# Two-branch pooling and convolution token mixer with gated merge and MLP

A Trainium2 kernel in Tile, and a series of changes to it. Each change is traced through the code, then its result is given.

The kernel processes 2048 tokens in two blocks of 1024, with activations and weights split into a high and a low F32R part and multiplied in three passes on TensorE. Large products run as octets: four weight blocks combined by Winograd's seven-product scheme, with raw blocks in the four "wr" slots and accumulators in PSUM. A main line of octets calls `bg()` after each product, and lanes of generators (convolution, pooling, norms, weight preparation) advance there by `yield` steps. `behind()` ties background instructions to main-line marks, and Tile orders all data through tile dependencies and slot releases. Intermediates such as `vd`, `ud`, `mxd` and `wpd` are kept in DRAM tiles and loaded back by the stage that consumes them.

## The inputs

The reference program's inputs, by name, type and shape:

~~~text
x: float32 [1, 2048, 1024]
norm_mix_pre: float32 [1, 1024]
w_in: float32 [1, 1024, 3584]
pool_w: float32 [1, 4, 128, 128]
pool_scale: float32 [1, 512]
w_pool_out: float32 [1, 512, 1024]
conv_w: float32 [1, 31, 512]
conv_b: float32 [1, 512]
conv_ln_g: float32 [1, 512]
conv_ln_b: float32 [1, 512]
w_conv_out: float32 [1, 512, 1024]
w_o: float32 [1, 1024, 1024]
norm_mix_post: float32 [1, 1024]
norm_mlp_pre: float32 [1, 1024]
w_up: float32 [1, 1024, 4096]
w_down: float32 [1, 4096, 1024]
norm_mlp_post: float32 [1, 1024]
~~~

## The kernel

This version passes the check below. Parts that the changes do not touch are left out, as marked.

~~~python
from contextlib import ExitStack, contextmanager, nullcontext
import concourse.bass as bass
import concourse.tile as tile
from concourse import mybir
from concourse._compat import with_exitstack
from concourse.masks import make_identity
F32 = mybir.dt.float32
F32R = mybir.dt.float32r
I32 = mybir.dt.int32
AF = mybir.ActivationFunctionType
ALU = mybir.AluOpType
NOSYNC = mybir.DependencyInfo(mybir.DependencyClass.NoSync, mybir.DependencyReason.SCHED_ONLY)
P = 128
D = 1024
SEQ = 2048
T = 512
TB = 1024
NB = SEQ // TB
DC = D // P
CPS = DC // 2
CW = 512
CC = CW // P
TAPS = 31
DFF = 4096
SLABS = DFF // D
WINDOWS = (2, 4, 8, 16)
HALO = 16
EPS = 1e-6
AHEAD = 260
URGENT = 1500
SQ = 2.0**-24
MAGIC = float(0x5F3759DF)
C_PRE = 0
C_PSC = 8
C_CB = 12
C_LG = 16
C_LB = 20
C_POST = 24
C_MPRE = 32
C_MPOST = 40
C_CNT = 48
C_CW = C_CNT + 4 * HALO
NCONST = C_CW + CC * TAPS
GLU, POOL, GA, GB = (((4, 2), (5, 3)), ((0, 1),), ((6, 8), (7, 9)), ((10, 12), (11, 13)))
IN_OCTS = GLU + POOL + GA + GB
START = ((0, 1), (0, 2), (1, 2), (1, 1), (0, 5), (0, 6), (0, 3), (0, 7))
START += ((1, 6), (0, 4), (1, 5), (1, 7), (1, 3), (1, 4))
ORDER = (1, 2, 6, 5, 7, 3, 4)
IDLE = (7, 5)
def f32(ap):
    return ap.bitcast(F32)
@with_exitstack
def block_kernel(
    ctx: ExitStack,
    tc: tile.TileContext,
    xt: bass.AP,
    w_in: bass.AP,
    w_pool: bass.AP,
    w_po: bass.AP,
    w_co: bass.AP,
    w_o: bass.AP,
# ... lines 62 to 65 left out
):
    nc = tc.nc
    def pool(name, bufs, stack=ctx, **kw):
        return stack.enter_context(tc.tile_pool(name=name, bufs=bufs, **kw))
    PS = dict(space=bass.MemoryType.PSUM)
    p_const = pool("const", 1)
    p_dram = pool("dram", 1, space=bass.MemoryType.DRAM)
    p_sm = pool("psm", 2)
    p_wr = pool("pwr", 4)
    p_ws = pool("pws", 2)
    p_wh = pool("pwh", 3)
    p_wl = pool("pwl", 3)
# ... lines 78 to 83 left out
    def mk(pl, tag, dt=F32, shape=(P, TB)):
        return pl.tile(list(shape), dt, tag=tag, name=nm(tag))
    def dram(tag, shape=(P, TB), dt=F32):
        return p_dram.tile(list(shape), dt, tag=nm(tag), name=nm(tag))
    def two(ap):
        return ap.rearrange("p (c t) -> p c t", c=2)
    def per_token(ap):
        return ap.unsqueeze(1).to_broadcast([P, 2, T])
    def add(o, a, b):
        return nc.vector.tensor_tensor(o, a, b, op=ALU.add)
    def sub(o, a, b):
        return nc.vector.tensor_tensor(o, a, b, op=ALU.subtract)
    def mul(o, a, b):
        return nc.vector.tensor_tensor(o, a, b, op=ALU.mult)
    def load(o, src):
        return nc.sync.dma_start(o, src)
    def aside(o, src):
        return nc.gpsimd.dma_start(o, src)
    def store(o, src):
        return nc.scalar.dma_start(o, src)
# ... lines 104 to 107 left out
    def ordered(i):
        to = marks.get(mybir.EngineType.PE)
        if to is not None:
            tc.add_manual_dep(i.ins, to.name, NOSYNC, reason="main line")
        return i
    class InOrder:
# ... lines 114 to 116 left out
        def skip(self):
            self.at = len(nc.cur_bb.bb.instructions)
        def __call__(self):
            for i in nc.cur_bb.bb.instructions[self.at :]:
                if i.engine in self.engines:
                    if i.engine in self.last:
                        tc.add_manual_dep(i, self.last[i.engine].name, NOSYNC, reason="in order")
# ... lines 124 to 126 left out
    def behind():
        traced = nc.cur_bb.bb.instructions
        last, at = traced[-1], dict(marks)
        yield
        start = next(k for k in reversed(range(len(traced))) if traced[k] is last) + 1
        for i in traced[start:]:
            to = at.get(i.engine, at.get(mybir.EngineType.PE))
            if to is not None:
                tc.add_manual_dep(i, to.name, NOSYNC, reason="background")
    cst = p_const.tile([P, NCONST], F32, tag="cst", name="cst")
    ident = p_const.tile([P, P], F32R, tag="ident", name="ident")
    ones = p_const.tile([P, P], F32R, tag="ones", name="ones")
    nc.gpsimd.memset(f32(ones), 1.0)
    inv_d = p_const.tile([P, 1], F32, tag="invd", name="inv_d")
    nc.gpsimd.memset(inv_d, 1.0 / D)
    inv_c = p_const.tile([P, 1], F32, tag="invc", name="inv_c")
    nc.gpsimd.memset(inv_c, 1.0 / CW)
    vd = [dram("vd", (P, TAPS - 1 + SEQ)) for _ in range(CC)]
    ud = [dram("ud", (P, HALO + SEQ)) for _ in range(CC)]
    def clear_halos():
        zero = mk(p_ws, "ws")[:, : TAPS - 1]
        nc.gpsimd.memset(zero, 0.0)
        for c in range(CC):
            aside(vd[c][:, : TAPS - 1], zero)
            aside(ud[c][:, :HALO], zero[:, :HALO])
# ... lines 152 to 159 left out
    fd, lod = {}, {}
    def col(i):
        return cst[:, i : i + 1]
    def split(src, pl, tag):
        hi = mk(pl, tag, F32R)
        lo = mk(pl, tag, F32R)
        nc.scalar.copy(hi, src)
        sub(lo, src, f32(hi))
        return hi, lo
    def split_w(src, n=TB, low=None, home=None):
        hi = mk(*(home or (p_wh, "wh")), F32R)
        lo = mk(*(home or (p_wl, "wl")), F32R)
# ... lines 172 to 177 left out
    ahead = [AHEAD]
    def load_w(src, key):
        with tc.high_priority(offset=ahead[0]):
            raw = mk(p_wr, "wr")
            load(raw, src)
            known = kept.get((key, "low"))
            w = split_w(raw) if known is None else None
            if key is None:
                return w
        if w is None:
            with tc.high_priority(offset=260):
                w = split_w(raw, low=known)
        if known is None:
            kept[key, "low"] = dram("kept")
            later.append((kept[key, "low"], f32(w[1])))
        return w
# ... lines 194 to 199 left out
    def passes(n):
        order = [(0, k, p) for k in range(n - 1) for p in (0, 1)]
        order += [(1, k, 0) for k in range(n - 1)]
        return order + [(0, n - 1, 0), (0, n - 1, 1), (1, n - 1, 0)]
    def matmuls(ps, w, at, rhs, start=True, stop=True, main=True):
        order = passes(len(rhs))
        for n, (wp, k, xp) in enumerate(order):
            i = nc.tensor.matmul(
                ps,
                w[wp][:, (at + k) * P : (at + k + 1) * P],
                rhs[k][xp],
                start=start and n == 0,
                stop=stop and n == len(order) - 1,
                skip_group_check=True,
            )
            if main and n == 0:
                ordered(i)
        return i
    def psum(lab):
        return ps_mm.tile([P, TB], F32, tag="mm", name=nm(lab))
# ... lines 220 to 235 left out
        def get(q):
            if q not in raw:
                raw[q] = mk(p_wr, "wr")
                load(raw[q], src[q])
            return raw[q]
# ... lines 241 to 286 left out
    def token_parts(ops, raw, pl, tag, tmp, order=(1, 2, 5, 6, 3, 7, 4)):
# ... lines 288 to 291 left out
        J = (0, 1)
        B = [(0, 0), (1, 0)], [(0, 1), (1, 1)], [(2, 0), (3, 0)], [(2, 1), (3, 1)]
# ... lines 294 to 327 left out
        def need(self, i):
            while len(self.ops.get(i, ())) < 2:
                next(self.gen)
            return self.ops[i]
    class Octet:
# ... lines 333 to 343 left out
        def prepare(self, i):
            self.w[i] = self.weight(i)
        def run(self, i, then, bg):
            w, cells = self.w.pop(i, None) or self.weight(i), self.parts.need(i)
            if then is not None:
                self.parts.need(then)
            acc = {1: "x", 2: "z", 6: "x", 5: "y", 7: "x", 3: "y", 4: "x"}[i]
            if i in (1, 2, 5):
                self.ps[acc] = psum(self.lab)
            ps = self.ps[acc]
            product(ps, w, cells, start=i in (1, 2, 5), stop=i in (2, 3, 4))
            flush()
            if i == 1:
                self.s1 = self.held(ps)
                if self.s2 is not None:
                    self.sink(0, 0, self.s2, self.s1)
            elif i == 2 and self.s1 is None:
                self.s2 = self.held(ps)
            elif i == 2:
                self.sink(0, 0, ps, self.s1)
            elif i == 6:
                self.s6 = self.held(ps)
            elif i == 5:
                self.s5 = self.held(ps)
            elif i == 7:
                self.sink(1, 1, ps, self.s5)
            elif i == 3:
                self.sink(0, 1, ps, self.s6)
            else:
                self.sink(1, 0, ps, None)
            bg()
    LOOK, NORM = (4, 4, 4, 2, 2, 2, 2, 2, 2), (0, 1)
    class Plain:
# ... lines 377 to 379 left out
        def get(self, q):
            self.raw[q] = mk(p_wr, "wr")
            load(self.raw[q], self.src[q])
# ... lines 383 to 385 left out
        def weight(self, m, t, k):
# ... lines 387 to 392 left out
            if not t:
                kept[self.key, (1, 2, "21", 4)[q], "low"] = o = dram("kept")
                aside(o, f32(w[1]))
            return w
        def prepare(self, *job):
            self.w[job] = self.weight(*job)
        def run(self, job, then, bg):
            m, t, k = job
            w = self.w.pop(job, None) or self.weight(*job)
            cells = self.parts.need(self.part(job))
            if then is not None:
                self.parts.need(then)
            if k == 0:
                self.ps = psum(self.lab)
            product(self.ps, w, cells, start=k == 0, stop=k == 1)
            flush()
            bg()
            if k and t:
                self.sink(m, t, self.ps, None)
            elif k:
                self.block[m] = tr()
                mark(nc.scalar.copy(self.block[m], self.ps))
        def norm(self, m):
            o = self.block[m]
            mul(two(o), two(o), per_token(r0[0]))
            self.sink(m, 0, o, None)
    def run_first(o, p, bg, dve):
        jobs = [(o, (m, 1, k)) for m in (0, 1) for k in (0, 1)]
        jobs += [(p, i) for i in (5, 6, 3, 7, 4)]
        for n, (u, i) in enumerate(jobs[:-1]):
            v, j = jobs[min(n + LOOK[n], len(jobs) - 1)]
            u.run(i, v.part(j) if v is o else j, bg)
            if n in NORM:
                dve.skip()
                o.norm(NORM.index(n))
                dve()
    def run_octets(octets, bg, left=None):
        jobs = [(octets[k], i) for k, i in START]
        jobs += [(o, i) for o in octets[2:] for i in ORDER]
        if left is not None:
            jobs.insert(1, (left, 4))
        for n, (o, i) in enumerate(jobs):
            o.run(i, jobs[min(n + (2 if n > 3 else 1), len(jobs) - 1)][1], bg)
            if (o, i) == (octets[1], 1):
                o.raw.clear()
    G = T // P
    def small(tag, n, dt=F32):
        return mk(p_sm, tag, dt, (P, 2 * G))[:, :n]
    def root_acc(st, ss, inv_n, at=0, start=None, stop=True):
        for g in range(G):
            nc.tensor.matmul(
                st[:, at + g : at + g + 1], ss[:, g * P : (g + 1) * P], inv_n,
                start=start is None or (start and g == 0), stop=stop, skip_group_check=True,
            )
    def root_psum():
        return mk(ps_rb, "rb", F32, (P, T))
    def idle(n, tile, to=None):
        for k in range(n):
# ... lines 451 to 454 left out
            if to is not None and k == 0:
                tc.add_manual_dep(i, to.name, NOSYNC, reason="in order")
        return tile
    def root_pe(*ss, inv_n):
        st = root_psum()
        for t, s in enumerate(ss):
            root_acc(st, s, inv_n, t * G)
        return st[:, : len(ss) * G]
    def root_dve(st, q=None):
# ... lines 464 to 496 left out
        return y
    def root_short(a, scale):
        n = a.shape[1]
        def sm(tag, dt=F32):
# ... lines 501 to 534 left out
    def spread_whole(y):
# ... lines 536 to 541 left out
        return rb
    def spread_pe(dg, w=None, order=False):
        rb = mk(ps_rb, "rb", F32, (P, T))
        if isinstance(dg, tuple):
# ... lines 546 to 563 left out
    def spread_steps(y, tmp, lag, got):
        halves = range(y.shape[1] // G)
        dgs = [spread_dve(y[:, t * G : (t + 1) * G], tmp) for t in halves]
        yield lag
        for t in halves:
            got(t, spread_pe(dgs[t]))
# ... lines 570 to 573 left out
    class Squares:
        def __init__(self, tmp):
            self.tmp, self.ss = tmp, None
        def add(self, src, scale=1.0, own=False):
            sq = src if own else mk(*self.tmp)
            nc.scalar.activation(sq, src, AF.Square, scale=scale)
            if self.ss is None:
                self.ss = sq
            else:
                add(self.ss, self.ss, sq)
        def total(self):
            o = self.ss[:, :T]
            add(o, o, self.ss[:, T:])
            return o
    def none():
        pass
# ... lines 590 to 596 left out
    BIG, TR = (p_big, "big"), (p_tr, "tr")
    W = HALO + TB
    def tr(dt=F32):
        return mk(*TR, dt)
    nc.scalar.activation(small("s1", G), f32(ones)[:, :G], AF.Sigmoid)
# ... lines 602 to 604 left out
    def window(n=TB):
        return mk(p_v, "v", F32, (P, n))
    ORDER_X = tuple((c, t) for t in (0, 1) for c in (0, 1, 2, 3))
# ... lines 608 to 613 left out
        def get(c, t):
            if (c, t) not in kept:
                kept[c, t] = make(c, t)
            return kept[c, t]
# ... lines 618 to 683 left out
    def in_stats(b):
        r = mk(p_ss, "r", F32, (P, W))[:, :TB]
        for t in (0, 1):
            sq = Squares(TR)
            for c in range(CPS):
                x = tr()
                load(x, xt[b, c, t])
                yield 1
                sq.add(x)
            yield 1
            ss = sq.total()
            yield 3
            def got(_, rb):
                nc.scalar.copy(r[:, t * T : (t + 1) * T], rb)
            yield from inv_rms_steps([ss], inv_d, TR, 4, got)
        r_in[b] = r
    def input_parts(b, ops):
        x = load_x(b, {})
        r = r_in[b]
        def make(c, t):
            gained(x[c, t], x[c, t], C_PRE, c)
            mul(two(x[c, t]), two(x[c, t]), per_token(r[:, t * T : (t + 1) * T]))
            return x[c, t]
        yield from token_parts(ops, lazily(make), *BIG, TR)
# ... lines 708 to 714 left out
        def one(u):
            sg = {}
            def sink(m, t, ps, s):
                g = block_out(ps, s)
                if m == 0:
                    sg[t] = g if s is not None else tr()
                    mark(nc.scalar.activation(sg[t], g, AF.Sigmoid))
                else:
                    sg[t, 1] = g
                if t in sg and (t, 1) in sg:
                    o = sg[t]
                    mul(o, o, sg[t, 1])
                    for i in (0, 1):
                        at = TAPS - 1 + b * TB + t * T
                        load(vd[2 * u + i][:, at : at + T], o[:, i * T : (i + 1) * T])
            if u == 0 and b == 0:
                return Plain(w_in[0], ("glu", 0), parts, sink, "glu")
            return Octet(w_in, u, b, parts, sink, "glu", "sums")
        return [one(0), one(1)]
    def pool_in(b, parts):
        def sink(m, t, ps, s):
            o = block_out(ps, s)
            if o is ps:
                o = tr()
                mark(nc.scalar.copy(o, ps))
            for i in (0, 1):
                at = HALO + b * TB + t * T
                load(ud[2 * m + i][:, at : at + T], o[:, i * T : (i + 1) * T])
        return [Octet(w_in, 2, b, parts, sink, "pool", "sums")]
    def gate(b, parts, at, to, lab, keep):
        def one(u):
            def sink(m, t, ps, s):
                g = block_out(ps, s)
                o = tr() if g is ps else g
                mark(nc.scalar.activation(o, g, AF.Sigmoid))
                store(to[b, u + 2 * m, t], o)
            return Octet(w_in, at + u, b, parts, sink, lab, keep)
        return [one(0), one(1)]
    sums, done = {}, set()
    def conv_steps(b, groups, ahead=True):
        def get(c):
            v = window(TAPS - 1 + TB)
            load(v, vd[c][:, b * TB : b * TB + TAPS - 1 + TB])
            return v
        v = None
        for c in groups:
            if v is None:
                v = get(c)
                yield 1
            nv = None
            acc = mk(p_y, "y")
            for k in range(TAPS):
                wk = col(C_CW + c * TAPS + k)
                if k == 0:
                    nc.vector.tensor_scalar(
                        acc, v[:, :TB], wk, col(C_CB + c), op0=ALU.mult, op1=ALU.add
                    )
                else:
                    nc.vector.scalar_tensor_tensor(
                        acc, v[:, k : k + TB], wk, acc, op0=ALU.mult, op1=ALU.add
                    )
                if ahead and k == 15 and c != groups[-1]:
                    nv = get(c + 1)
                yield
            v = nv
            if c == 0:
                sums[b] = mk(p_ss, "sm")
                nc.vector.tensor_copy(sums[b], acc)
            else:
                add(sums[b], sums[b], acc)
            load(yd[b, c, 0], acc)
            yield
    def norm_steps(b, lag):
# ... lines 788 to 805 left out
        for c in range(CC):
# ... lines 807 to 809 left out
            load(yd[b, c, 0], y[c])
            sq = ss if c == 0 else tr()
            nc.scalar.activation(sq, y[c], AF.Square)
            if c % 2:
# ... lines 814 to 817 left out
        r = mk(p_ss, "r", F32, (P, W))[:, :TB]
        halves = [ss[:, t * T : (t + 1) * T] for t in (0, 1)]
        def got(t, rb):
            nc.scalar.copy(r[:, t * T : (t + 1) * T], rb)
        yield from inv_rms_steps(halves, inv_c, TR, lag, got)
        prefetch(0)
        yield 1
        sg = {}
        for c in range(CC + 1):
            if c < CC:
                if c + 1 < CC:
                    prefetch(c + 1)
                mul(y[c], y[c], r)
                sg[c] = tr()
                nc.scalar.activation(
                    sg[c], y[c], AF.Sigmoid, scale=col(C_LG + c), bias=col(C_LB + c)
                )
                nc.scalar.activation(
                    y[c], y[c], AF.Identity, scale=col(C_LG + c), bias=col(C_LB + c)
                )
            if c:
                mul(y[c - 1], y[c - 1], sg[c - 1])
                load(zd[b, c - 1, 0], y[c - 1])
            yield 1
    pw = [p_pw.tile([P, CW], F32R, tag=f"pw{i}", name=f"pw{i}") for i in (0, 1)]
    wpd = [dram("wpd") for _ in range(CPS)]
    def pool_weight():
        raw = mk(p_wr, "wr")[:, :CW]
        load(raw, w_pool)
        yield 2
        for g in range(CC):
            at = slice(g * P, (g + 1) * P)
            nc.scalar.activation(raw[:, at], raw[:, at], AF.Copy, scale=col(C_PSC + g))
        nc.scalar.copy(pw[0], raw)
        sub(pw[1], raw, f32(pw[0]))
        yield
    def pool_weights():
        def get(g):
            t = tr()
            load(t, w_po[g])
            return t
        t = get(0)
        yield 2
        for g in range(CC):
            w = split(t, *TR)
            if g + 1 < CC:
                t = get(g + 1)
            yield 2
            ps = psum("mix")
            for h in (0, 1):
                h = slice(h * T, (h + 1) * T)
                matmuls(ps[:, h], pw, g, [tuple(p[:, h] for p in w)], main=False)
            o = tr()
            nc.scalar.copy(o, ps)
            yield 1
            for c in range(CPS):
                aside(
                    wpd[c].rearrange("p (q k m) -> p q k m", q=2, k=CC)[:, :, g],
                    o[:, 2 * c * P : 2 * (c + 1) * P].rearrange("p (q m) -> p q m", q=2),
                )
            yield
    def pool_steps(b, alone):
        def get(g):
            s, u = window(W), tr()
            load(s, ud[g][:, b * TB : b * TB + W])
            load(u, ud[g][:, HALO + b * TB : HALO + b * TB + TB])
            return s, u
        s, u = get(0)
        yield 1
        for g in range(CC):
            w, m = WINDOWS[g], 1
            while m < w:
                lo = HALO - (w - 2 * m)
                s2 = window(W) if alone or m in (2, 8) else mk(p_ss, "r", F32, (P, W))
                add(s2[:, lo:], s[:, lo:], s[:, lo - m : W - m])
                s, m = s2, 2 * m
                yield
            if b == 0:
                mul(
                    s[:, HALO : HALO + w],
                    s[:, HALO : HALO + w],
                    cst[:, C_CNT + g * HALO : C_CNT + g * HALO + w],
                )
            nc.vector.scalar_tensor_tensor(
                u, s[:, HALO:], 1.0 / w, u, op0=ALU.mult, op1=ALU.subtract
            )
            if g + 1 == CC:
                done.add(("windows", b))
            yield 1
            load(mxd[b, g, 0], u)
            if g + 1 < CC:
                s, u = get(g + 1)
            yield 2
    def cell_of(d, homes):
        hi, lo = (mk(*home, F32R) for home in homes)
        load(f32(lo), d)
        return hi, lo
    def parted(hi, lo):
        nc.scalar.copy(hi, f32(lo))
        sub(lo, f32(lo), f32(hi))
        return hi, lo
    def fetch(d, b):
        with tc.high_priority(offset=60):
            cells = [cell_of(d[b, c, 0], (BIG, BIG)) for c in range(CC)]
            return [parted(*c) for c in cells]
    def fetch_spread(d, b):
        homes = [BIG] * CC + [(p_ws, "ws")] * 2 + [TR] * 2
        cells = [cell_of(d[b, c, 0], (homes[c], homes[CC + c])) for c in range(CC)]
        return [parted(*c) for c in cells]
    def half(cells, t):
        return [tuple(p[:, t * T : (t + 1) * T] for p in hl) for hl in cells]
    def ahead_by_one(keys, fetch_one, n=1):
        coming = []
        for i, k in enumerate(keys):
            while len(coming) <= n and i + len(coming) < len(keys):
                coming.append(fetch_one(keys[i + len(coming)]))
            yield k, coming.pop(0)
    def branch_a(b, mixed, bg):
        def gate_of(k):
            sg = tr()
            with tc.high_priority(offset=150) if b else nullcontext():
                load(sg, sad[(b, *k)])
            return sg
        keys = [(c, t) for c in range(CPS) for t in (0, 1)]
        for (c, t), sg in ahead_by_one(keys, gate_of, 2):
            if t == 0:
                w = load_w(wpd[c], ("po", c))
            ps = psum("A")
            for q in (0, 1):
                i = matmuls(ps[:, q * T : (q + 1) * T], w, CC * q, half(mixed, t))
            mark(i)
            flush()
            with tc.high_priority(offset=URGENT):
                mark(mul(sg, ps, sg))
            load(mad[b, c, t], sg)
            bg()
    def merge(b, bg, made=none):
        z = fetch(zd, b)
        merged = {}
        def gate_of(k):
            sg, ma = tr(), tr()
            with tc.high_priority(offset=100) if b else nullcontext():
                load(sg, sbd[(b, *k)])
                load(ma, mad[(b, *k)])
            return sg, ma
        keys = [(c, t) for c in range(CPS) for t in (0, 1)]
        for (c, t), (sg, ma) in ahead_by_one(keys, gate_of, 1 + b):
            if t == 0:
                w = load_w(w_co[c], ("co", c))
            ps = psum("B")
            for q in (0, 1):
                i = matmuls(ps[:, q * T : (q + 1) * T], w, CC * q, half(z, t))
            mark(i)
            flush()
# ... lines 972 to 976 left out
            else:
                add(sg, sg, ma)
                merged[c, t] = split(sg, *BIG)
            bg()
        return merged
    q2, floors = {}, {}
    def out_proj(b, merged, halves, bg, made, early=none):
# ... lines 984 to 992 left out
        for ts in halves:
            sq = {t: Squares(TR) for t in ts}
            for c in range(CPS):
                ws = [load_w(w_o[c % 2, 2 * (c // 2) + i], ("wo", c, i)) for i in (0, 1)]
                for t in ts:
                    ps = psum("wo")
                    for i in (0, 1):
                        for k in (0, 1):
                            i_mm = matmuls(
                                ps[:, i * T : (i + 1) * T], ws[k], 4 * i,
                                cell_rhs([merged[2 * k + j, t] for j in (0, 1)]),
                                start=k == 0, stop=k == 1,
# ... lines 1005 to 1009 left out
                    gained(o[c, t], ps, C_POST, c)
                    bg()
                    if (c, t) == (1, 1):
                        early()
                    if chain is not None:
                        with behind():
                            if next(chain, 0) == 0 and c >= 2:
                                made(raw, 2)
            for t in ts:
                for c in range(CPS):
                    x[c, t] = mk(*BIG)
                    aside(x[c, t], xt[b, c, t])
            def roots(ts=ts, sq=sq):
                def got(k, rb):
                    rbs[ts[k]] = rb
                with tc.high_priority(offset=URGENT):
                    ss = [sq[t].total() for t in ts]
                    st = root_pe(*ss, inv_n=inv_d)
                    y = root_dve(st)
                    g = spread_steps(y, None, 1, got)
                    next(g)
                yield 1
                drain(g)
            chain = roots()
        return chain
    WO = tuple((o, i) for i in ((1, 2),) for o in (0, 1) for i in (1, 2))
    WO += tuple((o, i) for i in (6, 7, 4, 5, 3) for o in (0, 1))
    def merged_parts(ops, cells):
        raw = lambda c, t: cells[c, t]
        t1, t2 = {}, {}
        def minus(a, b, home=TR):
            o = mk(*home)
            sub(o, a, b)
            return o
        def part(i, j, x):
            ops.setdefault(i, []).append(split(x, *BIG))
        J = (0, 1)
        for j in J:
# ... lines 1048 to 1073 left out
        def get(q):
            t = mk(p_wr, "wr")
            load(t, src[q])
            return t
# ... lines 1078 to 1099 left out
    def out_proj_2(b, cells, made):
# ... lines 1101 to 1136 left out
        STEPS, MADE = {(1, 4): 1, (0, 5): 2}, ((0, 3), (1, 3))
# ... lines 1138 to 1170 left out
    def mlp_scale(b, buf):
# ... lines 1172 to 1188 left out
        if b:
            f = floors[b] = p_const.tile([P, G], F32, tag="floor", name="floor")
# ... lines 1191 to 1195 left out
        q = p_const.tile([P, 2 * G], F32, tag=f"q{b}", name=f"q{b}")
# ... lines 1197 to 1200 left out
    def mlp_up(b, parts):
        def one(u):
            f, other = {}, {}
            late = (b and u >= 2) or u >= 4
            def fetch_other():
                h = u - SLABS
                for k, at in (
# ... lines 1208 to 1212 left out
            def sink(m, t, ps, s):
                o = tr()
                if s is not None:
                    mark(add(o, ps, s))
# ... lines 1217 to 1220 left out
                def keep(i, cell, how=load):
                    fd[b, u, i] = dram("fd")
                    how(fd[b, u, i], cell)
                if (m, t) != (0, 1) or not late:
                    keep((m, t), o, store)
                if b and (m, t) == (0, 0):
                    for k, d in other.items():
                        if k == "T4":
                            sub(d, d, other["T2"])
                        else:
                            sub(d, o, d)
                        keep(k, d, aside)
                if len(f) == 3 and (1, 0) not in f:
                    d = tr()
                    sub(d, f[1, 1], f[0, 1])
                    keep("t3", d)
                    if late:
                        sub(f[0, 1], f[0, 1], f[0, 0])
                        keep("t1", f[0, 1])
                    if late:
                        e = f["e"] = tr()
                        add(e, d, f[0, 0])
                        keep("t2", e)
                if late and (m, t) == (1, 0):
                    h = tr()
                    sub(h, o, f["e"])
                    keep("t4", h)
            o = Octet(w_up, u, b, parts, sink, "up", "sums" if u < 2 else None)
            return then(fetch_other, o, 2 if u == 1 else 1) if b else o
        return [one(u) for u in range(2 * SLABS)]
    def chain_of(*gens):
        for g in gens:
            yield from g
    class Lane:
        def __init__(self, rate, *gens):
            self.rate, self.gens, self.credit, self.wait = rate, list(gens), 0, 0
        def __call__(self):
            if self.wait:
                self.wait -= 1
                return
            self.credit += self.rate
            while self.credit >= 1 and self.gens:
# ... lines 1263 to 1267 left out
                elif n:
                    self.wait, self.credit = n - 1, 0
        def empty(self):
            with behind():
                for g in self.gens:
                    drain(g)
            self.gens = []
    lanes = []
    def bg():
        with behind():
            for lane in lanes:
                lane()
    def drain(gen):
        for _ in gen:
            pass
    def empty():
        for lane in lanes:
            lane.empty()
        lanes.clear()
    def run(*octets, **left):
        run_octets([o for group in octets for o in group], bg, **left)
    ahead[0] = 45
# ... lines 1290 to 1296 left out
    def opening():
# ... lines 1298 to 1310 left out
        o1.run((0, 0, 1), None, none)
        with tc.high_priority(offset=URGENT):
            n0.sums()
            n0.root()
# ... lines 1315 to 1317 left out
        dve()
        o1.run((1, 0, 0), None, none)
        with tc.high_priority(offset=URGENT):
            n0.spread()
            n1.sums()
# ... lines 1323 to 1326 left out
        dve()
        o1.run((1, 0, 1), None, none)
        with tc.high_priority(offset=URGENT):
            cells0(2, 0), cells0(3, 0)
            parts.need(2)
            o2.prepare(2)
        dve()
        o2.run(1, None, none)
        with tc.high_priority(offset=URGENT):
            n1.spread()
            cells0(0, 1), cells0(1, 1)
            parts.need(8)
        dve()
        o2.run(2, None, none)
        dve.skip()
        with tc.high_priority(offset=URGENT):
            cells0(2, 1), cells0(3, 1)
            parts.need(3)
        dve()
    opening()
    clear_halos()
    tail = Lane(1.9, conv_steps(0, (0,)))
    stats = Lane(1, in_stats(1))
    weighing = Lane(1, pool_weight(), pool_weights())
    def then(f, o, at=4):
        was = o.run
        def run(i, *a):
            was(i, *a)
            if i == at:
                f()
        o.run = run
        return o
    def after_glu():
        ahead[0] = AHEAD
        lanes.append(tail)
    def more():
        lanes.append(weighing)
        tail.gens.append(chain_of(pool_steps(0, True), conv_steps(0, (1, 2, 3), False)))
        tail.rate = 3
    pi = pool_in(0, parts)[0]
    run_first(o1, then(lambda: lanes.append(stats), then(after_glu, o2, 6)), bg, dve)
    run(
        [then(more, pi)],
        gate(0, parts, 3, sad, "ga", "lows"),
        gate(0, parts, 5, sbd, "gb", "sums"),
        left=o2,
    )
    stats.empty()
    weighing.empty()
    rest = tail.gens
    mixed = fetch(mxd, 0)
    parts = Parts(lambda ops: input_parts(1, ops))
    lanes.clear()
    branch_a(0, mixed, parts.step)
    def marked(gen, k):
        yield from gen
        done.add(k)
    def behind_all(gen, *ks):
        while not done.issuperset(ks):
            yield 1
        yield from gen
    rest = [marked(chain_of(*rest), "conv")]
    lanes += [Lane(4, *rest, marked(norm_steps(0, 1), "norm"))]
    def parting():
        lanes[0].rate = 2.2
    def pooling():
        lanes[0].rate = 2.8
        lanes.append(Lane(1.7, pool_steps(1, False)))
        lanes.append(Lane(1.5, behind_all(conv_steps(1, (0, 1, 2, 3)), "conv", ("windows", 1))))
    pi = pool_in(1, parts)[0]
    g1 = glu(1, parts), gate(1, parts, 3, sad, "ga", "lows")
    run(
        [then(pooling, then(parting, pi, 5))],
        g1[0],
        g1[1],
        gate(1, parts, 5, sbd, "gb", "sums"),
    )
    conv1 = lanes.pop()
    empty()
    conv1.rate = 0.5
    lanes.append(conv1)
    merged = merge(0, bg)
    fetched = []
    conv1.rate = 6
# ... lines 1411 to 1431 left out
        def get(s, o, home):
            t = home()
            (load if part == 1 else aside)(t, w_down[2 * s + o, part - 1])
            return t
# ... lines 1436 to 1470 left out
    LAST = SLABS - 1
    SHARED, ALONE = (5, 6, 3, 7), (4,)
    FO = (p_fo, "fo")
# ... lines 1474 to 1477 left out
    def weight_down(i, s, o, home=None):
        def get(q):
            t = mk(p_wr, "wr")
            load(t, w_down[2 * s + o, q] if isinstance(q, int) else wsum[s, o])
            return t
# ... lines 1483 to 1489 left out
        with tc.high_priority(offset=AHEAD):
# ... lines 1491 to 1498 left out
            return split_w(get({1: 0, 2: 1, 4: 3}[i]), home=home)
    def token_cells(s, i, b, home=TR, hi_home=BIG):
        ready = s >= 2 or (b and s)
        a, m = {
# ... lines 1503 to 1575 left out
        def fetch(self, cells):
            for c in cells:
                self.x[c] = mk(*BIG)
                load(self.x[c], x1d[self.b, c, self.t])
# ... lines 1580 to 1617 left out
    HT = T // 2
    HG = G // 2
# ... lines 1620 to 1729 left out
    END = jobs[-SLABS:]
    FILL = (0, SHARED[-1], 0)
# ... lines 1732 to 1747 left out
    LEVEL = ORDER
    def level_weight(part, p, n):
        with tc.high_priority(offset=AHEAD):
            t = mk(p_wr, "wr")
            o = {1: 2 * n, 2: 2 * (n + 2), 4: 2 * (n + 2) + 1}.get(p)
            load(t, level[part, p, n] if o is None else w_down[o, part - 1])
            return split_w(t)
# ... lines 1755 to 1762 left out
    def level_loads(part, p, homes, units=range(SLABS)):
        with tc.high_priority(offset=AHEAD):
            los = [mk(*homes, F32R) for _ in units]
            for u, lo in zip(units, los):
                load(f32(lo), level_cell(part, p, u))
        return los
    def level_cells():
        def get(u, which):
            b, v = {22: (1, u + SLABS), 12: (1, u), 11: (0, u), 21: (0, u + SLABS)}[which]
            t = mk(*(BIG if u % 2 else FO))
            aside(t, fd[b, v, (1, 0)])
            return t
# ... lines 1775 to 1777 left out
        NEED = (22, 12, 11, 21)
# ... lines 1779 to 1802 left out
    def level_parts(los, sooner=AHEAD):
        with tc.high_priority(offset=sooner):
            return [parted(mk(*BIG, F32R), lo) for lo in los]
    sums_of, taken_of = {}, {}
    def level_product(p, w, cells):
# ... lines 1808 to 1818 left out
        with tc.high_priority(offset=AHEAD):
# ... lines 1820 to 1824 left out
            else:
                of, k = {2: (1, (0, 0)), 7: (5, (1, 1)), 3: (6, (0, 1))}[p]
                c00[k] = taken_of[of]
                mark(add(c00[k], ps, c00[k]))
        bg()
    def level_half(p, n, w, cells):
        a = {1: "x", 2: "z", 6: "x", 7: "x", 4: "x", 5: "y", 3: "y"}[p]
        if p in (1, 2, 5) and n == 0:
            sums_of[a] = psum("down")
        ps = sums_of[a]
        product(
            ps, w, cells, start=p in (1, 2, 5) and n == 0, stop=p in (2, 4, 3) and n == 1
        )
        if n:
# ... lines 1839 to 1841 left out
            if p in (2, 3, 7, 4):
                fin[k[1], 0].ready[k[0]] = c00[k]
        bg()
    cells = {}
    merged = Parts(lambda ops: merged_parts(ops, cells))
# ... lines 1847 to 1849 left out
            merged.step()
    cells.update(merge(1, none, made))
    parts = Parts(lambda ops: token_parts(ops, lambda c, t: parts.raw(c, t), *BIG, TR))
    chain = out_proj_2(1, merged, parts.some)
    lanes += [Lane(1, chain)]
    filler()
    octs = mlp_up(1, parts)
    then(lambda: lanes.extend([Lane(1, chain_of(level_weights(1, 0, fo), level_weights(1, 1, fo), scales()))]), octs[1], 1)
    got = []
    then(lambda: got.append(level_loads(1, LEVEL[0], BIG)), octs[-1], 5)
    then(lambda: got.append(level_loads(1, LEVEL[1], BIG)), octs[-1], 3)
    then(lambda: got.append(level_parts(got.pop(0), 40)), octs[-1], 7)
    run(octs)
    empty()
    coming = got
    w = [level_weight(1, LEVEL[0], k) for k in (0, 1)]
    here, coming = coming[0], coming[1:]
    for n, p in enumerate(LEVEL):
        with behind():
            if n + 1 < len(LEVEL):
                following = [level_weight(1, LEVEL[n + 1], k) for k in (0, 1)]
                there = level_parts(coming.pop(0))
            else:
                following = [weight_down(jobs[0][1], jobs[0][0], o) for o in (0, 1)]
            if n + 2 < len(LEVEL):
                coming.append(level_loads(1, LEVEL[n + 2], (BIG, TR, BIG, TR, BIG)[n]))
            else:
                coming.append(token_cells(*jobs[n + 2 - len(LEVEL)], BIG))
        level_product(p, w, here)
        w, here = following, there
    HALVES = [(p, n) for p in LEVEL for n in (0, 1)]
    at = next(n for n, job in enumerate(jobs) if job[1] in ALONE)
    PREPARE = (0, 3, 0)
    items = jobs[:at] + HALVES + jobs[at:]
    loads, split_of, weights = {}, {}, {}
    def loads_at(n):
        if n < len(items) and n not in loads:
            loads[n] = True
            if len(items[n]) == 3:
                split_of[n] = token_cells(*items[n], BIG if n < 4 else TR)
            else:
                p, h = items[n]
                loads[n] = level_loads(2, p, BIG if n % 4 < 2 else TR, range(2 * h, 2 * h + 2))
    def parts_at(n):
        if n < len(items) and len(items[n]) == 2 and n not in split_of:
# ... lines 1895 to 1954 left out
def kernel(**inputs):
# ... lines 1956 to 1959 left out
    def tiles(w):
        k, m = w.shape
        return w.reshape(k // P, P, m // P, P).transpose(2, 1, 0, 3)
    def pairs(w):
        return tiles(w).reshape(4, 2, P, 4, P).transpose(0, 2, 1, 3, 4)
    def cols(w):
        return w.reshape(-1, P).T
    def octets(w, which):
        t = tiles(w)
        o = [
            [t[2 * pair[m] : 2 * pair[m] + 2, :, 4 * k : 4 * k + 4] for m in (0, 1) for k in (0, 1)]
            for pair in which
        ]
        return np.stack([np.stack(q) for q in o]).transpose(0, 1, 3, 2, 4, 5).reshape(-1, 4, P, D)
    counts = np.stack(
        [w / np.minimum(np.arange(1, HALO + 1, dtype=np.float32), w) for w in WINDOWS]
    ).astype(np.float32)
    params = np.concatenate(
        [
# ... lines 1979 to 1983 left out
            cols(g["norm_mix_post"]),
            cols(g["norm_mlp_pre"]),
            cols(g["norm_mlp_post"]),
            np.broadcast_to(counts.reshape(1, -1), (P, 4 * HALO)),
            g["conv_w"].reshape(TAPS, CC, P).transpose(2, 1, 0).reshape(P, CC * TAPS),
        ],
        axis=1,
    )
    up_octs = [(4 * s + e, 4 * s + 2 + e) for s in range(SLABS) for e in (0, 1)]
    arrays = {
        "xt": g["x"].reshape(NB, 2, T, CPS, 2, P).transpose(0, 3, 1, 5, 4, 2).reshape(NB, CPS, 2, P, TB),
        "w_in": octets(g["w_in"], IN_OCTS),
        "w_pool": g["pool_w"].transpose(2, 0, 1).reshape(P, CW),
        "w_po": g["w_pool_out"].reshape(CC, P, D),
        "w_co": pairs(g["w_conv_out"]).reshape(4, P, D),
        "w_o": octets(g["w_o"], ((0, 2), (1, 3))),
        "w_up": octets(g["w_up"], up_octs),
        "w_down": np.concatenate([octets(w, ((0, 2), (1, 3))) for w in g["w_down"].reshape(4, D, D)]),
        "params": params,
    }
    arrays = {k: np.ascontiguousarray(a) for k, a in arrays.items()}
    nc = bacc.Bacc("TRN2", target_bir_lowering=False, num_devices=1, dynamic_dma_scratch_size=1024)
    args = [nc.dram_tensor(k, a.shape, F32, kind="ExternalInput").ap() for k, a in arrays.items()]
    args.append(nc.dram_tensor("out", (NB, CPS, 2, P, TB), F32, kind="ExternalOutput").ap())
    with tile.TileContext(nc) as tc:
        block_kernel(tc, *args)
    r = run_bass_kernel_spmd(nc, [arrays], core_ids=[0])
    y = np.asarray(r.results[0]["out"]).reshape(NB, CPS, 2, P, 2, T)
    return y.transpose(0, 2, 5, 1, 4, 3).reshape(1, SEQ, D)
~~~

## The check

Each version is built for the chip and then run in the instruction-level simulator with its race detector on. The run must end, and the outputs must be finite and agree with the reference within bounds. A version can fail by a data race (a PSUM bank conflict among them), a semaphore race, a deadlock, NaN or inf, wrong values, a read of memory that it has not written, or a refusal by the build. The simulator fills memory that was never written with NaN and refuses most reads of bytes that still belong to an earlier tile. Tile gives a tile its slot at its first write; tiles of one tag take their slots in the order in which the code first writes them, while other ready work may be reordered; a deadlock over slots is found when the kernel is built.

## Change 1, to the kernel above

~~~diff
--- before.py
+++ after.py
@@ -853,13 +853,13 @@
         yield
     def pool_weights():
         def get(g):
-            t = tr()
+            t = mk(p_wr, "wr")
             load(t, w_po[g])
             return t
         t = get(0)
         yield 2
         for g in range(CC):
-            w = split(t, *TR)
+            w = split_w(t)
             if g + 1 < CC:
                 t = get(g + 1)
             yield 2
~~~

The change makes pool_weights load each w_po[g] into a "wr" tile of p_wr and split it with split_w, where both steps used p_tr. Two things are to be checked: whether a "wr" tile loaded ahead by get can be released without waiting on a later "wr" tile, and whether the "wh" and "wl" tiles held across yield 2 can be released without waiting on main-line splits queued behind them.

`p_wr` has four bufs. The host's `octets` gives each octet four blocks, and the octets' `get(q)` keeps each in a "wr" tile. The sums in `Octet.run` are Winograd's: product 6 adds blocks 2 and 3 and subtracts block 0, and product 3 subtracts that sum from block 1.

After `more()`, `pool_weight` uses three `bg()` calls. The fourth loads `t`; the sixth splits it and calls `get(1)`. That sixth call follows product 2 of `octets[2]`, whose blocks 0 and 1 hold two slots. The new `t` takes the third and block 2 the fourth, so block 3 waits. Blocks 0 and 2 await the sum with block 3, and block 1 awaits product 3. `t` awaits the `split_w` of `g = 1`, which is traced four calls later, after product 3, and whose "wh" tile comes after those of products 6, 5, 7 and 3. No slot can be released.

"wh" and "wl" have three slots each. The first pair holds one of each until its six "mix" matmuls; the circle is already closed at "wr".

Verdict: it deadlocks.

Result: the version deadlocked.

~~~text
DeadlockException: Deadlock detected!
Tile wr_542_1714 (needed by I-1715, InstDMACopy from kernel.py::99) is waiting for a slot of tag 'wr' of pool 'pwr' (bufs=4); all of that tag's slots are held by wr_521_1625, wr_529_1664, wr_540_1710, wr_541_1712.
Tile big_736_2589 (needed by I-2590, InstDMACopy from kernel.py::99) is waiting for a slot of tag 'big' of pool 'pbig' (bufs=28); all of that tag's slots are held by big_271_465, big_272_466, big_273_469, big_274_470, big_287_526, big_288_527, big_289_530, big_290_531, big_305_623, big_306_624, big_307_627, big_308_628, big_314_649, big_315_650, big_317_655, big_318_656, big_325_695, big_326_696, big_328_701, big_329_702, big_357_848, big_358_849, big_360_854, big_361_855, big_371_896, big_372_897, big_374_902, big_375_903.
[cut]
~~~

## Change 2, to the kernel above

~~~diff
--- before.py
+++ after.py
@@ -941,7 +941,7 @@
         keys = [(c, t) for c in range(CPS) for t in (0, 1)]
         for (c, t), sg in ahead_by_one(keys, gate_of, 2):
             if t == 0:
-                w = load_w(wpd[c], ("po", c))
+                w = load_w(w_po[c], ("po", c))
             ps = psum("A")
             for q in (0, 1):
                 i = matmuls(ps[:, q * T : (q + 1) * T], w, CC * q, half(mixed, t))
~~~

The change makes branch_a load its weights from the input w_po[c] where it loaded them from the DRAM tile wpd[c]. Two things are to be checked: whether w_po[c] holds its blocks in the (q k m) order that the matmuls of branch_a index, and whether pool_w and the C_PSC scale enter the product of psum("A") exactly once.

On the host, `w_po` is `g["w_pool_out"].reshape(CC, P, D)`, so `w_po[c]` is row block c with all 1024 output columns. `branch_a` passes `CC * q` as `at`, and `matmuls` reads columns `(at + k) * P` against `mixed[k]`. Position 4q + k must therefore hold row block k of output block 2c + q, which is the order the `"p (q k m) -> p q k m"` scatter gives `wpd[c]`. In `w_po[c]` that position holds row block c of output block 4q + k. For c = 0, q = 0, k = 1, pooled group 1 meets the rows of group 0 and output columns 128 to 255.

`pool_steps` stores `u` in `mxd` as the window mean minus the input, with neither factor applied. `pool_weight` puts `C_PSC` and `w_pool` into `pw`, and `pool_weights` multiplies `pw` into `wpd`. `branch_a` no longer loads `wpd`, so both factors enter `psum("A")` zero times instead of once.

Every byte read has been written, so the numbers are finite. The wrong product is gated into `mad` and carried to the output.

Verdict: it gives wrong values.

Result: the version gave wrong values.

~~~text
output 0 (1, 2048, 1024): relative error 8.403e-01 (under 2e-2 is asked for); farthest at (0, 1542, 710): -5.4346089363098145 for 1.9082233905792236
~~~

## Change 3, to the kernel above

~~~diff
--- before.py
+++ after.py
@@ -904,7 +904,7 @@
             if g + 1 == CC:
                 done.add(("windows", b))
             yield 1
-            load(mxd[b, g, 0], u)
+            hl = split(u, *TR)
             if g + 1 < CC:
                 s, u = get(g + 1)
             yield 2
~~~

The change replaces pool_steps' DMA of u into mxd[b, g, 0] with a split of u into two p_tr tiles named hl. Two things are to be checked: whether every mxd[b, g, 0] is written before fetch(mxd, b) reads it, and whether the two added "tr" tiles per group can take and release their slots among the other users of p_tr.

In `pool_steps`, `u` is the finished result of group g: `scalar_tensor_tensor` writes the window mean minus the input into it. The removed line `load(mxd[b, g, 0], u)` carried it to DRAM. The new line writes `hl`, two SBUF tiles, and the generator goes on to `get(g + 1)`; the rest of `pool_steps` does not touch `mxd`.

After the first run, `mixed = fetch(mxd, 0)` calls `cell_of(d[b, c, 0], ...)` for four groups, and each does `load(f32(lo), d)` over a whole [128, 1024] DRAM tile. Tile can order that load only after writes that exist, and the store that made it valid is gone. The tile holds the simulator's fill, so the load of the first group brings in nothing but NaN. Whatever the tile held before, no instruction puts `u` into it, so the harm does not rest on the fill.

The slots are no obstacle. `split` writes `hi` with `nc.scalar.copy` and `lo` with `sub`, which also reads `hi`. Nothing in `pool_steps` reads the pair afterwards, so both "tr" tiles end with that `sub`.

Verdict: it produces NaN or inf.

Result: the version produced NaN or inf.

~~~text
NonfiniteError: mxd_178_177 has 131072 nan elements, 100%
~~~

## Change 4, to the kernel above

~~~diff
--- before.py
+++ after.py
@@ -852,16 +852,11 @@
         sub(pw[1], raw, f32(pw[0]))
         yield
     def pool_weights():
-        def get(g):
+        for g in range(CC):
             t = tr()
             load(t, w_po[g])
-            return t
-        t = get(0)
-        yield 2
-        for g in range(CC):
+            yield 2
             w = split(t, *TR)
-            if g + 1 < CC:
-                t = get(g + 1)
             yield 2
             ps = psum("mix")
             for h in (0, 1):
~~~

The change makes pool_weights load w_po[g] at the start of its own iteration, followed by yield 2, where it loaded one group ahead. Two things are to be checked: whether t, the split pair w and o can each get a "tr" slot without waiting on a tile queued behind them, and whether all four groups have been written to every wpd[c] before branch_a loads it.

In the kernel above, `get(g + 1)` runs right behind the split, so `t`, `hi`, `lo` and the next `t` can be live together: four "tr" tiles. Here `t` ends with the `sub` of its own split. The group holds `t`, `hi`, `lo`, then `hi`, `lo`, and then `o`, never more than three. Each is freed by the group's own instructions, which `behind()` ties only to marks already set: `t` by the split, the pair by six matmuls, `o` by four `aside` transfers. For g = 0 all these steps keep their old calls, and each later `t` is taken later. The demand on "tr" shrinks at its peak, and `t` waits on nothing queued behind it.

A group now takes six `bg()` calls (2, 2, 1 and a bare yield). After `more()` there are 25 calls. `pool_weight` takes three, groups 0 to 2 issue their `aside` in calls 9, 15 and 21, and group 3 reaches its split in call 24. `weighing.empty()` then drains the rest of group 3. It stands before `branch_a(0, ...)`, so all writes of every `wpd[c]` are traced first, and Tile orders the loads after them.

Verdict: it passes the check.

Result: the version passed the check.

## Change 5, on top of change 4

~~~diff
--- before.py
+++ after.py
@@ -1367,7 +1367,6 @@
         left=o2,
     )
     stats.empty()
-    weighing.empty()
     rest = tail.gens
     mixed = fetch(mxd, 0)
     parts = Parts(lambda ops: input_parts(1, ops))
@@ -1988,8 +1987,8 @@
     arrays = {
         "xt": g["x"].reshape(NB, 2, T, CPS, 2, P).transpose(0, 3, 1, 5, 4, 2).reshape(NB, CPS, 2, P, TB),
         "w_in": octets(g["w_in"], IN_OCTS),
-        "w_pool": g["pool_w"].transpose(2, 0, 1).reshape(P, CW),
-        "w_po": g["w_pool_out"].reshape(CC, P, D),
+        "w_pool": g["pool_w"].transpose(1, 0, 2).reshape(P, CW),
+        "w_po": pairs(g["w_pool_out"]).reshape(4, P, D),
         "w_co": pairs(g["w_conv_out"]).reshape(4, P, D),
         "w_o": octets(g["w_o"], ((0, 2), (1, 3))),
         "w_up": octets(g["w_up"], up_octs),
~~~

The change removes weighing.empty() before branch_a and alters the host layouts of w_pool and w_po. Two things are to be checked: whether pool_weights has issued every write of wpd before lanes.clear() and the loads in branch_a, and whether the new w_pool and w_po layouts match the blocks that pool_weights multiplies and scatters into wpd.

`weighing` joins `lanes` in `more()`. From there `run_octets` makes 25 `bg()` calls: four for the end of `START` and seven for each of three octets. `pool_weight` takes three. A group of `pool_weights` takes six, with its `aside` transfers in the sixth, so groups 0, 1 and 2 write `wpd` in calls 9, 15 and 21. Group 3 loads `t` in call 22 and splits it in call 24. The line that drained the remainder is the removed `weighing.empty()`, and `lanes.clear()` drops the lane. Index g = 3 of `[:, :, g]` covers 2 × 128 of the 1024 columns of each `wpd[c]`. They stay unwritten, and `load_w(wpd[c], ("po", c))` reads them as NaN.

The layouts are a second fault. A matmul computes `lhsT.T @ rhs` (the Trainium skill, "TensorE: Matmul & The Clock Gate"), so `pw` needs the contracted output index of `pool_w` on its partitions. `transpose(1, 0, 2)` puts another index there, and `pairs` makes `w_po[g]` something other than row block g. These errors are finite and show only in the compared output; the unwritten read comes first.

Verdict: it produces NaN or inf.

Result: the version produced NaN or inf.

~~~text
NonfiniteError: wpd_196_213 has 32768 nan elements, 25%
~~~

## Change 6, on top of change 4

~~~diff
--- before.py
+++ after.py
@@ -45,6 +45,7 @@
 IN_OCTS = GLU + POOL + GA + GB
 START = ((0, 1), (0, 2), (1, 2), (1, 1), (0, 5), (0, 6), (0, 3), (0, 7))
 START += ((1, 6), (0, 4), (1, 5), (1, 7), (1, 3), (1, 4))
+START_2 = ((0, 1), (1, 1), (0, 2), (1, 2)) + START[4:]
 ORDER = (1, 2, 6, 5, 7, 3, 4)
 IDLE = (7, 5)
 def f32(ap):
@@ -426,15 +427,17 @@
                 dve.skip()
                 o.norm(NORM.index(n))
                 dve()
-    def run_octets(octets, bg, left=None):
-        jobs = [(octets[k], i) for k, i in START]
-        jobs += [(o, i) for o in octets[2:] for i in ORDER]
-        if left is not None:
-            jobs.insert(1, (left, 4))
+    def run_octets(octets, bg, left=None, start=START):
+        jobs = [(octets[k], i) for k, i in start]
+        jobs += [(o, i) for k, o in enumerate(octets) for i in ORDER if (k, i) not in start]
+        clear = {
+            max(jobs.index((octets[k], i)) for i in (1, 2) if (k, i) in start): octets[k]
+            for k in (1, 2) if (k, 2) in start
+        }
         for n, (o, i) in enumerate(jobs):
             o.run(i, jobs[min(n + (2 if n > 3 else 1), len(jobs) - 1)][1], bg)
-            if (o, i) == (octets[1], 1):
-                o.raw.clear()
+            if n in clear:
+                clear[n].raw.clear()
     G = T // P
     def small(tag, n, dt=F32):
         return mk(p_sm, tag, dt, (P, 2 * G))[:, :n]
@@ -840,37 +843,11 @@
                 load(zd[b, c - 1, 0], y[c - 1])
             yield 1
     pw = [p_pw.tile([P, CW], F32R, tag=f"pw{i}", name=f"pw{i}") for i in (0, 1)]
-    wpd = [dram("wpd") for _ in range(CPS)]
     def pool_weight():
         raw = mk(p_wr, "wr")[:, :CW]
         load(raw, w_pool)
-        yield 2
-        for g in range(CC):
-            at = slice(g * P, (g + 1) * P)
-            nc.scalar.activation(raw[:, at], raw[:, at], AF.Copy, scale=col(C_PSC + g))
         nc.scalar.copy(pw[0], raw)
         sub(pw[1], raw, f32(pw[0]))
-        yield
-    def pool_weights():
-        for g in range(CC):
-            t = tr()
-            load(t, w_po[g])
-            yield 2
-            w = split(t, *TR)
-            yield 2
-            ps = psum("mix")
-            for h in (0, 1):
-                h = slice(h * T, (h + 1) * T)
-                matmuls(ps[:, h], pw, g, [tuple(p[:, h] for p in w)], main=False)
-            o = tr()
-            nc.scalar.copy(o, ps)
-            yield 1
-            for c in range(CPS):
-                aside(
-                    wpd[c].rearrange("p (q k m) -> p q k m", q=2, k=CC)[:, :, g],
-                    o[:, 2 * c * P : 2 * (c + 1) * P].rearrange("p (q m) -> p q m", q=2),
-                )
-            yield
     def pool_steps(b, alone):
         def get(g):
             s, u = window(W), tr()
@@ -899,10 +876,19 @@
             if g + 1 == CC:
                 done.add(("windows", b))
             yield 1
-            load(mxd[b, g, 0], u)
+            hl = split(u, *TR)
             if g + 1 < CC:
                 s, u = get(g + 1)
             yield 2
+            ps = psum("mix")
+            for t in (0, 1):
+                h = slice(t * T, (t + 1) * T)
+                matmuls(ps[:, h], pw, g, [tuple(p[:, h] for p in hl)], main=False)
+            o = tr()
+            nc.scalar.activation(o, ps, AF.Copy, scale=col(C_PSC + g))
+            yield
+            load(mxd[b, g, 0], o)
+            yield
     def cell_of(d, homes):
         hi, lo = (mk(*home, F32R) for home in homes)
         load(f32(lo), d)
@@ -936,7 +922,7 @@
         keys = [(c, t) for c in range(CPS) for t in (0, 1)]
         for (c, t), sg in ahead_by_one(keys, gate_of, 2):
             if t == 0:
-                w = load_w(wpd[c], ("po", c))
+                w = load_w(w_po[c], ("po", c))
             ps = psum("A")
             for q in (0, 1):
                 i = matmuls(ps[:, q * T : (q + 1) * T], w, CC * q, half(mixed, t))
@@ -1019,6 +1005,9 @@
                     rbs[ts[k]] = rb
                 with tc.high_priority(offset=URGENT):
                     ss = [sq[t].total() for t in ts]
+                if ts == halves[-1]:
+                    yield 1
+                with tc.high_priority(offset=URGENT):
                     st = root_pe(*ss, inv_n=inv_d)
                     y = root_dve(st)
                     g = spread_steps(y, None, 1, got)
@@ -1241,7 +1230,7 @@
                     sub(h, o, f["e"])
                     keep("t4", h)
             o = Octet(w_up, u, b, parts, sink, "up", "sums" if u < 2 else None)
-            return then(fetch_other, o, 2 if u == 1 else 1) if b else o
+            return then(fetch_other, o, 1) if b else o
         return [one(u) for u in range(2 * SLABS)]
     def chain_of(*gens):
         for g in gens:
@@ -1342,7 +1331,6 @@
     clear_halos()
     tail = Lane(1.9, conv_steps(0, (0,)))
     stats = Lane(1, in_stats(1))
-    weighing = Lane(1, pool_weight(), pool_weights())
     def then(f, o, at=4):
         was = o.run
         def run(i, *a):
@@ -1355,7 +1343,7 @@
         ahead[0] = AHEAD
         lanes.append(tail)
     def more():
-        lanes.append(weighing)
+        pool_weight()
         tail.gens.append(chain_of(pool_steps(0, True), conv_steps(0, (1, 2, 3), False)))
         tail.rate = 3
     pi = pool_in(0, parts)[0]
@@ -1367,7 +1355,6 @@
         left=o2,
     )
     stats.empty()
-    weighing.empty()
     rest = tail.gens
     mixed = fetch(mxd, 0)
     parts = Parts(lambda ops: input_parts(1, ops))
@@ -1854,7 +1841,7 @@
     then(lambda: got.append(level_loads(1, LEVEL[0], BIG)), octs[-1], 5)
     then(lambda: got.append(level_loads(1, LEVEL[1], BIG)), octs[-1], 3)
     then(lambda: got.append(level_parts(got.pop(0), 40)), octs[-1], 7)
-    run(octs)
+    run(octs, start=START_2)
     empty()
     coming = got
     w = [level_weight(1, LEVEL[0], k) for k in (0, 1)]
@@ -1988,8 +1975,8 @@
     arrays = {
         "xt": g["x"].reshape(NB, 2, T, CPS, 2, P).transpose(0, 3, 1, 5, 4, 2).reshape(NB, CPS, 2, P, TB),
         "w_in": octets(g["w_in"], IN_OCTS),
-        "w_pool": g["pool_w"].transpose(2, 0, 1).reshape(P, CW),
-        "w_po": g["w_pool_out"].reshape(CC, P, D),
+        "w_pool": g["pool_w"].transpose(1, 0, 2).reshape(P, CW),
+        "w_po": pairs(g["w_pool_out"]).reshape(4, P, D),
         "w_co": pairs(g["w_conv_out"]).reshape(4, P, D),
         "w_o": octets(g["w_o"], ((0, 2), (1, 3))),
         "w_up": octets(g["w_up"], up_octs),
~~~

The change applies pool_w and C_PSC to the pooled activations in pool_steps, feeds w_po to branch_a directly, and rewrites the job list of run_octets with START_2. Two things are to be checked: whether all seven products of o2, including the one handed over as left, are issued, and whether pool_steps(0, True) has issued all four mxd stores before fetch(mxd, 0).

`opening()` runs products 1 and 2 of `o2`. `run_first` walks `jobs[:-1]`, which covers 5, 6, 3 and 7 and leaves out `(p, 4)`. Product 4 was passed on as `left=o2`. `run_octets` still accepts `left`, but the line `jobs.insert(1, (left, 4))` is gone and the new body does not use the argument, so product 4 is never traced.

In `Octet.run`, product 4 calls `self.sink(1, 0, ps, None)`. In `glu` that call sets `sg[0, 1]`, which triggers the stores for t = 0. With u = 1 these are columns 30 to 541 of `vd[2]` and `vd[3]`. `conv_steps(0, (1, 2, 3), False)` later loads `vd[2][:, 0:1054]`: 30 halo columns, 512 that were never written, and 512 of t = 1. The unwritten half is NaN.

The `mxd` stores are in time. Twelve calls at rate 1.9 precede `more()` and issue 20 of the 31 taps. At rate 3 the four stores then fall in calls 9, 13, 17 and 22 of the 25 that remain before `fetch(mxd, 0)`.

Verdict: it produces NaN or inf.

Result: the version produced NaN or inf.

~~~text
NonfiniteError: vd_6_91 has 65536 nan elements, 48.57685009487666%
~~~
